# A change to a kernel

A Trainium2 kernel in raw Bass. Each change is traced through the code before it is run; then its result is given, and at the end why.

## The inputs

From the reference program:

~~~python
D_MODEL = 1024
BATCH = 1
SEQ = 1024
DEPTH = 2
CHUNK = 64
Q_BLOCK = 128
HEAD_DIM = 64
N_FOX_HEADS = D_MODEL // HEAD_DIM
FOX_WIDTH = N_FOX_HEADS * HEAD_DIM
N_DIFF_HEADS = D_MODEL // (2 * HEAD_DIM)
DIFF_QK_WIDTH = N_DIFF_HEADS * HEAD_DIM
DIFF_V_DIM = 2 * HEAD_DIM
DIFF_WIDTH = N_DIFF_HEADS * DIFF_V_DIM
N_A_LAYERS = DEPTH // 2
N_B_LAYERS = DEPTH - N_A_LAYERS
NUM_BUCKETS = 32
MAX_DISTANCE = 128
RMS_EPS = 1e-6
NEG_INF = -1e30
kernel_name = "yoco_fox_diffattn_hybrid"
_drawn_inputs = setup_inputs
def setup_inputs(seed: int = 0) -> dict:
    key = jax.random.key(seed)
    ks = jax.random.split(key, 24)
    f32 = jnp.float32
    D = D_MODEL
    a_in_cols = 4 * FOX_WIDTH + N_FOX_HEADS
    b_in_cols = 2 * DIFF_QK_WIDTH + DIFF_WIDTH
    kv_cols = 2 * DIFF_QK_WIDTH + DIFF_WIDTH
    def nrm(k, shape, scale):
        return jax.random.normal(k, shape, f32) * scale
    def gain(k, shape):
        return 1.0 + 0.05 * jax.random.normal(k, shape, f32)
    return {
        "x": jax.random.normal(ks[0], (BATCH, SEQ, D), f32),
        "a_norm": gain(ks[1], (N_A_LAYERS, D)),
        "a_w_in": nrm(ks[2], (N_A_LAYERS, D, a_in_cols), D ** -0.5),
        "a_b_f": jax.random.uniform(ks[3], (N_A_LAYERS, N_FOX_HEADS), f32, 1.0, 4.0),
        "a_q_norm": gain(ks[4], (N_A_LAYERS, HEAD_DIM)),
        "a_k_norm": gain(ks[5], (N_A_LAYERS, HEAD_DIM)),
        "a_w_out": nrm(ks[6], (N_A_LAYERS, FOX_WIDTH, D), FOX_WIDTH ** -0.5),
        "kv_norm": gain(ks[7], (D,)),
        "kv_w": nrm(ks[8], (D, kv_cols), D ** -0.5),
        "kv_k_norm": gain(ks[9], (2, HEAD_DIM)),
        "rel_bias": nrm(ks[10], (NUM_BUCKETS, 2, N_DIFF_HEADS), 0.5),
        "b_norm": gain(ks[11], (N_B_LAYERS, D)),
        "b_w_in": nrm(ks[12], (N_B_LAYERS, D, b_in_cols), D ** -0.5),
        "b_q_norm": gain(ks[13], (N_B_LAYERS, 2, HEAD_DIM)),
        "b_lam_q1": nrm(ks[14], (N_B_LAYERS, HEAD_DIM), 0.1),
        "b_lam_k1": nrm(ks[15], (N_B_LAYERS, HEAD_DIM), 0.1),
        "b_lam_q2": nrm(ks[16], (N_B_LAYERS, HEAD_DIM), 0.1),
        "b_lam_k2": nrm(ks[17], (N_B_LAYERS, HEAD_DIM), 0.1),
        "b_sub_norm": gain(ks[18], (N_B_LAYERS, DIFF_V_DIM)),
        "b_w_out": nrm(ks[19], (N_B_LAYERS, DIFF_WIDTH, D), DIFF_WIDTH ** -0.5),
    }
def setup_inputs(seed=0):
    import zlib
    import numpy as np
    out = dict(_drawn_inputs(seed))
    spreads = {}
    factors = {'a_q_norm': 6.064,
     'a_k_norm': 5.214,
     'kv_k_norm': 2.72,
     'b_q_norm': 3.099,
     'b_lam_q1': 8.0,
     'b_sub_norm': 3.406}
    for name, (base, spread) in spreads.items():
        noise = np.random.default_rng([zlib.crc32(name.encode()), seed]).standard_normal(out[name].shape)
        drawn = base * np.exp(spread * noise) if base else spread * noise
        out[name] = __import__('jax').numpy.asarray(drawn.astype(out[name].dtype))
    for name, factor in factors.items():
        out[name] = (out[name] * factor).astype(out[name].dtype)
    return out
~~~

## The kernel

This version passes the check below. Parts that the changes do not touch are left out, as marked.

~~~python
import math
from contextlib import ExitStack
import concourse.bass as bass
from concourse import mybir
P = 128
SEQ = 1024
D_MODEL = 1024
HEAD_DIM = 64
N_FOX_HEADS = D_MODEL // HEAD_DIM
N_DIFF_HEADS = D_MODEL // (2 * HEAD_DIM)
PAIRS = D_MODEL // (2 * HEAD_DIM)
TILES = SEQ // P
K_TILES = D_MODEL // P
CHUNK = 64
NUM_BUCKETS = 32
BANK = 512
OUT_CHUNKS = D_MODEL // BANK
CHUNKS_PER_LAYER = PAIRS + OUT_CHUNKS
RMS_EPS = 1e-6
NEG_INF = -1e30
SCALE = HEAD_DIM ** -0.5
LAMBDA_INIT = 0.8 - 0.6 * math.exp(-0.3)
BAND_LEN = 3 * P
REL_LEN = 2 * BAND_LEN
Q_COL, GATE_COL, K_COL, V_COL = 0, P, 2 * P, 3 * P
PAIR_LOADS = (4, 6)
BIAS_LOADS = (2, 6)
FREE = 1
SPLIT_EARLY = 6
RES_SLOTS = 2
F32 = mybir.dt.float32
F32R = mybir.dt.float32r
BF16 = mybir.dt.bfloat16
ALU = mybir.AluOpType
ACT = mybir.ActivationFunctionType
AX_X = mybir.AxisListType.X
def score_chunks(step):
    return 1 if step < BANK // P else 2
def banks_before(step):
    return sum(score_chunks(s) for s in range(step))
BANKS_PER_PAIR = banks_before(TILES)
def units(step):
    return [(c, range(4 * c, min(4 * c + 4, step + 1)), banks_before(step) + c)
            for c in range(score_chunks(step))]
def first_schedule():
    order = [("norm", 0), ("norm", 1), ("turn", 0), ("norm", 2), ("turn", 1), ("project", 0),
             ("norm", 3), ("turn", 2), ("norm", 4), ("turn", 3), ("parts", 0), ("project", 1), ("qk", 0),
             ("norm", 5), ("turn", 4), ("norm", 6), ("turn", 5), ("parts", 1), ("project", 2), ("qk", 1),
             ("norm", 7), ("turn", 6), ("turn", 7), ("parts", 2), ("project", 3), ("qk", 2), ("forget", 0)]
    for t in range(4, TILES - 1):
        order += [("parts", t - 1), ("project", t), ("qk", t - 1)]
    return order
def second_schedule():
    order = []
    for t in range(TILES):
        order.append(("out", t))
        if t >= 1:
            order.append(("norm", t - 1))
        if t >= 2:
            order.append(("turn", t - 2))
    order += [("split", 0), ("norm", 7), ("turn", 6), ("project", 0), ("turn", 7)]
    for t in range(1, TILES - 1):
        order += [("project", t), ("parts", t - 1), ("qk", t - 1)]
    return order
def encoder(nc, x, a_norm, a_w_in, a_b_f, a_q_norm, a_k_norm, a_w_out, kv_norm, kv_w,
# ... lines 66 to 68 left out
    def sb(name, shape, dt=F32):
        return ctx.enter_context(nc.sbuf_tensor(name, shape, dt))
    def sem(name):
        return ctx.enter_context(nc.semaphore(name))
    def ps(name, shape, dt=F32):
        return ctx.enter_context(nc.psum_tensor(name, shape, dt))
    x_rows = x.rearrange("b (t p) d -> (b t) p d", p=P)
    out_rows = out.rearrange("b (t p) d -> (b t) p d", p=P)
    hidden = nc.dram_tensor("hidden", [TILES, P, D_MODEL], F32).ap()
    decay_dram = nc.dram_tensor("decay_dram", [N_FOX_HEADS, SEQ], F32).ap()
    far_dram = nc.dram_tensor("far_dram", [2 * N_DIFF_HEADS, REL_LEN], F32).ap()
    band_dram = nc.dram_tensor("band_dram", [2 * N_DIFF_HEADS, P * BAND_LEN], F32).ap()
    with ctx:
# ... lines 82 to 93 left out
        gate = sb("gate", [P, TILES, P])
# ... lines 95 to 205 left out
        out_read = sem("out_read")
        rows_ready = sem("rows_ready")
# ... lines 208 to 216 left out
        def as_f32(ap):
            return ap.bitcast(F32)
        def tile_no(layer, chunk, t):
            return TILES * (chunk + CHUNKS_PER_LAYER * layer) + t
        def chunk_no(layer, chunk):
            return chunk + CHUNKS_PER_LAYER * layer
        def block_no(layer, pair, step):
            return TILES * (pair + PAIRS * layer) + step
        def bank_no(layer, pair, uses):
            return BANKS_PER_PAIR * (pair + PAIRS * layer) + uses
        def loads_until(layer, chunk):
            before = 16 * layer * (PAIR_LOADS[0] * PAIRS + OUT_CHUNKS)
            if isinstance(chunk, int) and chunk >= PAIRS:
                return before + 16 * (PAIR_LOADS[layer] * PAIRS + chunk - PAIRS + 1)
            return before + 16 * PAIR_LOADS[layer] * (chunk + 1)
        def over_pairs(eng, body):
            with eng.Fori(0, PAIRS // 2 - 1) as turn:
                for parity in range(2):
                    body(turn * 2 + parity, parity, True)
            body(PAIRS - 2, 0, True)
            body(PAIRS - 1, 1, False)
        def finished(pair, step, has_next):
            if step <= 1:
                return pair, TILES - 2 + step
            return (pair + 1, step - 2) if has_next else None
        def values_part(layer, parity, t, h):
            both = v_parts[:, parity, t, :]
            if layer:
                return both[:, h * P:(h + 1) * P]
            return both.rearrange("p (m h d) -> p m h d", m=2, h=2)[:, :, h, :]
        def value_columns(layer, bank):
            cols = bank[:, V_COL:V_COL + P]
            return cols if layer else cols.rearrange("p (m d) -> p m d", m=2)
        out_both = out_ps[:, 0:2 * P].rearrange("p (m q) -> p m q", m=2)
        out_parts = out_ps[:, :].rearrange("p (m h q) -> p m h q", m=2, h=2)
        block = ctx.enter_context(nc.Block())
        @block.sync
        def _(sp):
            def weight_sources(layer):
                if layer == 0:
                    w = a_w_in[0].rearrange("(p kt) n -> p kt n", kt=K_TILES)
                    return [(w, n * D_MODEL, P, col) for n, col in enumerate((Q_COL, K_COL, V_COL, GATE_COL))]
                wb = b_w_in[0].rearrange("(p kt) n -> p kt n", kt=K_TILES)
                wkv = kv_w.rearrange("(p kt) n -> p kt n", kt=K_TILES)
                half = N_DIFF_HEADS * HEAD_DIM
                return [(wb, 0, HEAD_DIM, Q_COL), (wb, half, HEAD_DIM, Q_COL + HEAD_DIM), (wb, 2 * half, P, GATE_COL),
                        (wkv, 0, HEAD_DIM, K_COL), (wkv, half, HEAD_DIM, K_COL + HEAD_DIM), (wkv, 2 * half, P, V_COL)]
# ... lines 264 to 275 left out
            def load_bias(layer, pair):
                if not (layer == 0 and isinstance(pair, int) and pair == 0):
                    for m in range(2):
                        sp.wait_ge(scores_read[m], FREE + bank_no(layer, pair, 0))
                for m in range(2):
                    if layer == 0:
# ... lines 282 to 294 left out
            def load_residual(layer, n):
                half, t = divmod(n, TILES)
                source = (hidden if layer else x_rows)[t][:, half * BANK:(half + 1) * BANK]
                sp.dma_start(residual[:, n % RES_SLOTS, :], source).then_inc(res_loaded[n % RES_SLOTS], 16)
            def store_rows(layer, n):
                half, t = divmod(n, TILES)
                sp.wait_ge(proj_read, tile_no(layer, PAIRS, n) + 1)
                target = (out_rows if layer else hidden)[t][:, half * BANK:(half + 1) * BANK]
                sp.dma_start(target, rows[:, t, half * BANK:(half + 1) * BANK]).then_inc(rows_stored, 16)
# ... lines 304 to 316 left out
            for n, v in enumerate((b_lam_q1, b_lam_k1, b_lam_q2, b_lam_k2)):
                sp.dma_start(lam_vec[:, n, :], v[0:1, :].broadcast_to([P, HEAD_DIM])).then_inc(consts_loaded, 16)
            sp.dma_start(forget_bias[:, :], a_b_f[0].rearrange("(h o) -> h o", o=1)).then_inc(consts_loaded, 16)
            sp.dma_start(rel_table[:, :], rel_bias.rearrange("b m h -> b (m h)")).then_inc(consts_loaded, 16)
# ... lines 321 to 356 left out
        def _(pool):
            def scale_weights(layer, chunk, k_tiles):
                pool.wait_ge(weights_loaded, loads_until(layer, chunk))
                for kt in k_tiles:
                    w = w_raw[:, kt, :]
                    if isinstance(chunk, int) and chunk >= PAIRS:
                        gain = out_gain[:, layer:layer + 1].broadcast_to([P, BANK])
                    elif layer == 0:
                        gain = w_gain[:, 0, kt:kt + 1].broadcast_to([P, BANK])
                    else:
                        w = w.rearrange("p (g n) -> p g n", g=2)
                        gain = w_gain[:, 1:3, kt:kt + 1].broadcast_to([P, 2, BANK // 2])
                    nc.gpsimd.tensor_tensor(w, w, gain, ALU.mult).then_inc(weights_scaled, 1)
            def row_inverse_rms(layer, t):
                n = TILES * layer + t
                pool.wait_ge(x_sq_ready, n + 1)
                nc.gpsimd.tensor_scalar(x_mean[:, t:t + 1], x_sq[:, t:t + 1], 1.0 / D_MODEL, RMS_EPS,
                                        ALU.mult, ALU.add).then_inc(x_mean_ready, 1)
                pool.wait_ge(x_mean_ready, n + 1)
                nc.gpsimd.tensor_tensor(x_inv[:, t:t + 1], x_mean[:, t:t + 1], neg_half[:, 0:1],
                                        ALU.pow).then_inc(x_inv_ready, 1)
            def inverse_rms(n):
                pool.wait_ge(sum_sq_ready, n + 1)
                nc.gpsimd.tensor_tensor(mean_sq[:, :], sum_sq[:, :], head_eps[:, :], ALU.add).then_inc(mean_sq_ready, 1)
                pool.wait_ge(mean_sq_ready, n + 1)
                nc.gpsimd.tensor_tensor(inv_rms[:, :], mean_sq[:, :], neg_half[:, :], ALU.pow).then_inc(inv_rms_ready, 1)
            def inverse_sub_rms(n):
                pool.wait_ge(sub_sq_ready, n + 1)
                nc.gpsimd.tensor_tensor(sub_mean[:, :], sub_sq[:, :], sub_eps[:, :], ALU.add).then_inc(sub_mean_ready, 1)
                pool.wait_ge(sub_mean_ready, n + 1)
                nc.gpsimd.tensor_tensor(sub_inv[:, :], sub_mean[:, :], neg_half[:, 0:1], ALU.pow
                                        ).then_inc(sub_inv_ready, 1)
# ... lines 389 to 404 left out
            for layer in range(2):
# ... lines 406 to 414 left out
                scale_weights(layer, 1, range(K_TILES))
                if layer == 1:
                    for m in range(2):
                        pool.wait_ge(scores_read[m], FREE + bank_no(1, 0, 0))
                    nc.gpsimd.memset(score_bias[0:CHUNK, :, SEQ - CHUNK:SEQ], NEG_INF).then_inc(mask_done, 1)
                else:
                    pool.wait_ge(out_gain_ready, 2)
                def body(pair, parity, has_next):
                    for step in range(TILES):
                        if finished(pair, step, has_next):
                            tile = finished(pair, step, has_next)
                            inverse_rms(block_no(layer, *tile))
                        if 3 <= step < 7:
                            scale_weights(layer, pair + 2, range(2 * step - 6, 2 * step - 4))
                        if layer == 1:
                            inverse_sub_rms(TILES * pair + step)
                over_pairs(pool, body)
        @block.tensor
        def _(pe):
            def project(layer, chunk, t):
                n = tile_no(layer, chunk, t)
                if not (isinstance(n, int) and n < 2):
                    pe.wait_ge(proj_read, n - 1)
                for kt in range(K_TILES):
                    if t == 0:
                        pe.wait_ge(weights_lo, K_TILES * chunk_no(layer, chunk) + kt + 1)
                    for i, (a, w) in enumerate(((act_hi, w_hi), (act_hi, w_lo), (act_lo, w_hi))):
                        mm = nc.tensor.matmul(proj_ps[t % 2][:, :], a[:, kt, t * P:(t + 1) * P], w[:, kt, :],
# ... lines 443 to 447 left out
                    yield
            def run(pieces, n=K_TILES):
                for _ in range(n):
                    next(pieces, None)
            def turn_x(layer, t):
                n = TILES * layer + t
                pe.wait_ge(x_normed, n + 1)
                x_strided = probs[:, t % 2, :].rearrange("p (f k) -> p k f", k=K_TILES)
                for b in range(2):
                    if n >= 1:
                        pe.wait_ge(xT_hi[b], n)
                        pe.wait_ge(xT_lo[b], n)
                    for i in range(4):
                        mm = nc.tensor.transpose(pT_ps[b][:, i * P:(i + 1) * P], x_strided[:, 4 * b + i, :],
                                                 ident[:, :])
                    mm.then_inc(xT_ready[b], 1)
            def turn_qk(layer, pair, t):
                n = block_no(layer, pair, t)
                pe.wait_ge(proj_read, tile_no(layer, pair, t) + 1)
                if not (isinstance(n, int) and n == 0):
                    pe.wait_ge(qkT_lo_ready, n)
                for i in range(2):
                    mm = nc.tensor.transpose(turn_ps[:, i, :], qk_normed[:, i, :], ident[:, :])
                mm.then_inc(qkT_ready, 1)
            def turn_out(layer, t, g):
                n = 2 * (TILES * layer + t) + g
                pe.wait_ge(rows_ready, block_no(layer, PAIRS - 1, t) + 1)
                if t == 0 and g == 0:
                    pe.wait_ge(qkT_lo_ready, block_no(layer, PAIRS, 0))
                if n:
                    pe.wait_ge(oT_lo, n)
                for i in range(4):
                    mm = nc.tensor.transpose(turn_ps[:, i, :], rows[:, t, (4 * g + i) * P:(4 * g + i + 1) * P],
                                             ident[:, :])
                mm.then_inc(oT_ready, 1)
            def project_out(layer, half, t):
                if half == 0:
                    pe.wait_ge(oT_lo, 2 * (TILES * layer + t) + 2)
                return project(layer, PAIRS + half, t)
            def forget_gates():
                pe.wait_ge(wf_lo_ready, K_TILES)
                pe.wait_ge(wf_padded, 2)
                for b in range(2):
                    pe.wait_ge(xT_lo[b], TILES)
                for c in range(2):
                    for kt in range(K_TILES):
                        for i, (a, w) in enumerate(((act_hi, wf_hi), (act_lo, wf_hi), (act_hi, wf_lo))):
                            mm = nc.tensor.matmul(score_ps[c][:, :], w[:, kt, :], a[:, kt, c * BANK:(c + 1) * BANK],
                                                  start=(kt == 0 and i == 0), stop=(kt == K_TILES - 1 and i == 2))
                    mm.then_inc(forget_ready, 1)
            def scores(layer, pair, parity, step, c):
                if c == 0:
                    pe.wait_ge(qkT_lo_ready, block_no(layer, pair, step) + 1)
                width = min(BANK, (step + 1) * P - c * BANK)
                for m in range(2):
                    pe.wait_ge(scores_read[m], FREE + bank_no(layer, pair, banks_before(step) + c))
                diagonal = layer == 0 and c == score_chunks(step) - 1
                for i, (a, b) in enumerate(((q_hi, k_hi), (q_hi, k_lo), (q_lo, k_hi))):
                    for m in range(2):
                        half = slice(HEAD_DIM * m, HEAD_DIM * (m + 1))
                        mm = nc.tensor.matmul(score_ps[m][:, 0:width], a[half, step * P:(step + 1) * P],
                                              b[half, parity, c * BANK:c * BANK + width],
                                              start=(i == 0), stop=(i == 2 and not diagonal))
                        if i == 2 and not diagonal:
                            mm.then_inc(scores_ready[m], 1)
                if diagonal:
                    for m in range(2):
                        nc.tensor.matmul(score_ps[m][:, width - P:width], ident_bf[:, :], causal_bf[:, :],
                                         start=False, stop=True).then_inc(scores_ready[m], 1)
            def turn_probs(layer, pair, step, c, blocks, before):
                for m in range(2):
                    if c == 0:
                        pe.wait_ge(probs_ready[m], block_no(layer, pair, step) + 1)
                    pe.wait_ge(pT_lo_ready[m], FREE + bank_no(layer, pair, before))
                    for i, kb in enumerate(blocks):
                        mm = nc.tensor.transpose(pT_ps[m][:, i * P:(i + 1) * P], probs[:, m, kb * P:(kb + 1) * P],
                                                 ident[:, :])
                    mm.then_inc(pT_ready[m], 1)
            def times_values(layer, pair, parity, step, c, blocks, before):
                if c == 0:
                    pe.wait_ge(out_read, FREE + block_no(layer, pair, step))
                for m in range(2):
                    pe.wait_ge(pT_lo_ready[m], FREE + bank_no(layer, pair, before) + 1)
                for i, kb in enumerate(blocks):
                    queries = slice(i * P, (i + 1) * P)
                    first, last = kb == 0, kb == step
                    if layer == 0:
                        for m in range(2):
                            mm = nc.tensor.matmul(out_parts[:, m, :, :], v_parts[:, parity, kb, m * P:(m + 1) * P],
                                                  pT_parts[:, m, :, queries],
                                                  start=(first and m == 0), stop=(last and m == 1))
                    else:
                        for i, (v, part) in enumerate(((0, 0), (0, 1), (1, 0))):
                            mm = nc.tensor.matmul(out_both, v_parts[:, parity, kb, v * P:(v + 1) * P],
                                                  pT_parts[:, :, part, queries],
                                                  start=(first and i == 0), stop=(last and i == 2))
                mm.then_inc(pT_used, 1)
            def turn_values(layer, pair, step):
                pe.wait_ge(outT_ready, block_no(layer, pair, step) + 1)
                for m in range(2):
                    if layer == 0:
                        mm = nc.tensor.matmul(out_ps[:, m * HEAD_DIM:(m + 1) * HEAD_DIM], outT[:, m, :],
                                              ident_pair[:, :], start=True, stop=True)
                    else:
                        mm = nc.tensor.transpose(out_ps[:, m * P:(m + 1) * P], outT[:, m, :], ident[:, :])
                mm.then_inc(out_turned, 1)
            pe.wait_ge(consts_loaded, 16 * 16)
            for n in range(2):
                nc.tensor.matmul(score_ps[n][0:2 * N_DIFF_HEADS, 0:BAND_LEN], rel_table[:, :],
                                 onehot[:, n * BAND_LEN:(n + 1) * BAND_LEN], start=True, stop=True
                                 ).then_inc(rel_ready, 1)
            pe.sem_inc(pT_used, FREE)
            pe.wait_ge(ident_done, 5)
            for layer in range(2):
                for what, t in (second_schedule() if layer else first_schedule()):
                    if what == "turn":
                        turn_x(layer, t)
                    elif what == "project":
                        for b in range(2):
                            pe.wait_ge(xT_lo[b], TILES * layer + t + 1)
                        run(project(layer, 0, t))
                    elif what == "qk":
# ... lines 570 to 574 left out
                for b in range(2):
                    pe.wait_ge(xT_lo[b], TILES * (layer + 1))
                if layer == 0:
                    pe.wait_ge(forget_step, 2)
                scores(layer, 0, 0, 0, 0)
                def body(pair, parity, has_next):
                    for step in range(TILES):
                        if step == 0:
                            pieces = project(layer, pair, TILES - 1)
                        elif has_next:
                            pieces = project(layer, pair + 1, step - 1)
                        elif step >= 3:
                            pieces = project_out(layer, 0, step - 3)
                        else:
                            pieces = iter(())
                        todo = units(step)
                        run(pieces, 1)
                        if score_chunks(step) == 2:
                            scores(layer, pair, parity, step, 1)
                        if step >= 1:
                            turn_values(layer, pair, step - 1)
                        run(pieces, 4)
                        if not has_next and step >= 2:
                            turn_out(layer, step - 2, 0)
                        turn_probs(layer, pair, step, *todo[0])
                        run(pieces, 2)
                        tile = finished(pair, step, has_next)
                        if tile:
                            turn_qk(layer, *tile)
                        else:
                            turn_out(layer, step - 2, 1)
                        for n, unit in enumerate(todo):
                            if n == len(todo) - 1:
                                if step + 1 < TILES:
                                    scores(layer, pair, parity, step + 1, 0)
                                elif has_next:
                                    scores(layer, pair + 1, 1 - parity, 0, 0)
                            times_values(layer, pair, parity, step, *unit)
# ... lines 613 to 625 left out
        def _(act):
            def split_weights(layer, chunk, k_tiles):
                n = chunk_no(layer, chunk)
                for kt in k_tiles:
                    act.wait_ge(weights_scaled, K_TILES * n + kt + 1)
                    if not (isinstance(n, int) and n == 0):
                        if kt < K_TILES - 1:
                            act.wait_ge(weights_used, (K_TILES - 1) * (n - 1) + kt + 1)
                        else:
                            act.wait_ge(proj_ready, TILES * n)
                    nc.scalar.activation(w_hi[:, kt, :], w_raw[:, kt, :], ACT.Copy).then_inc(weights_hi, 1)
            def row_squares(layer, t):
                n = TILES * layer + t
                if layer == 0:
                    act.wait_ge(x_loaded[t], 16)
                else:
                    act.wait_ge(proj_read, tile_no(0, PAIRS + 1, t) + 1)
                if n >= 2:
                    act.wait_ge(xT_ready[1], n - 1)
                nc.scalar.activation(probs[:, t % 2, :], rows[:, t, :], ACT.Square,
                                     accum_out=x_sq[:, t:t + 1]).then_inc(x_sq_ready, 1)
            def turned_x(layer, t):
                for b in range(2):
                    act.wait_ge(xT_ready[b], TILES * layer + t + 1)
                    nc.scalar.activation(act_hi[:, 4 * b:4 * b + 4, t * P:(t + 1) * P],
                                         pT_ps[b][:, :].rearrange("p (k n) -> p k n", k=4), ACT.Copy
                                         ).then_inc(xT_hi[b], 1)
            def tile_parts(layer, pair, parity, t):
                n = tile_no(layer, pair, t)
                bank = proj_ps[t % 2]
                act.wait_ge(proj_ready, n + 1)
                if not (isinstance(n, int) and n == 0):
                    act.wait_ge(proj_read, n)
                both = bank[:, :].rearrange("p (a w c) -> p a w c", a=2, w=2)[:, :, 0, :]
                nc.scalar.activation(squares[:, :, :], both, ACT.Square).then_inc(squares_ready, 1)
                nc.scalar.activation(values_part(layer, parity, t, 0), value_columns(layer, bank), ACT.Copy)
                nc.scalar.activation(gate[:, t, :], bank[:, GATE_COL:GATE_COL + P], ACT.Tanh, scale=0.5
                                     ).then_inc(tanh_ready, 1)
            def turned_qk(layer, pair, parity, t):
                act.wait_ge(qkT_ready, block_no(layer, pair, t) + 1)
                nc.scalar.activation(q_hi[:, t * P:(t + 1) * P], turn_ps[:, 0, :], ACT.Copy,
                                     scale=qk_gain[:, layer:layer + 1])
                nc.scalar.activation(k_hi[:, parity, t * P:(t + 1) * P], turn_ps[:, 1, :], ACT.Copy
                                     ).then_inc(qkT_hi_ready, 1)
            def turned_out(layer, t, g):
                act.wait_ge(oT_ready, 2 * (TILES * layer + t) + g + 1)
                nc.scalar.activation(act_hi[:, 4 * g:4 * g + 4, t * P:(t + 1) * P], turn_ps[:, :, :], ACT.Copy
                                     ).then_inc(oT_hi, 1)
            def turned_probs(layer, pair, c, blocks, before):
                width = len(blocks) * P
                act.wait_ge(pT_used, FREE + bank_no(layer, pair, before))
                for m in range(2):
                    act.wait_ge(pT_ready[m], bank_no(layer, pair, before) + 1)
                    nc.scalar.activation(pT_parts[:, m, 0, 0:width], pT_ps[m][:, 0:width], ACT.Copy
                                         ).then_inc(pT_hi_ready[m], 1)
            def forget_gates():
                act.wait_ge(forget_step, 3)
                nc.scalar.activation(forget_exp, forget_exp, ACT.Exp).then_inc(forget_act, 1)
                act.wait_ge(forget_act, 1)
                nc.scalar.activation(forget_log, forget_exp, ACT.Ln, bias=1.0).then_inc(forget_act, 1)
            for ready in pT_hi_ready:
                act.sem_inc(ready, FREE)
            for layer in range(2):
                for what, t in (second_schedule() if layer else first_schedule()):
                    if what == "norm":
# ... lines 691 to 693 left out
                        if layer == 0 and t == 4:
                            act.wait_ge(lam_step, 2)
                            nc.scalar.activation(lam_exp, lam_dot, ACT.Exp).then_inc(lam_exp_ready, 1)
                            act.wait_ge(ident_done, 5)
                            for part in (wf_hi, wf_lo):
                                zeros = ident[:, N_FOX_HEADS:].unsqueeze(1).broadcast_to(
                                    [P, K_TILES, P - N_FOX_HEADS])
                                nc.scalar.activation(part[:, :, N_FOX_HEADS:], zeros, ACT.Copy, scale=0.0
                                                     ).then_inc(wf_padded, 1)
                            act.wait_ge(wf_loaded, 16)
                            for kt in range(K_TILES):
                                nc.scalar.activation(wf_hi[:, kt, 0:N_FOX_HEADS], wf_raw[:, kt, :], ACT.Copy,
# ... lines 706 to 710 left out
                    elif what == "qk":
                        if layer == 0 and t == 0:
                            act.wait_ge(out_gain_ready, 2)
                        turned_qk(layer, 0, 0, t)
                    elif what == "forget":
# ... lines 716 to 720 left out
                def body(pair, parity, has_next):
                    for step in range(TILES):
# ... lines 723 to 726 left out
                        for m in range(2):
                            act.wait_ge(neg_max_ready, block_no(layer, pair, step) + 1)
                            row = probs[:, m, 0:(step + 1) * P]
                            nc.scalar.activation(row, row, ACT.Exp, bias=neg_max[:, m:m + 1],
# ... lines 731 to 743 left out
                        if layer == 1:
                            act.wait_ge(pT_used, FREE + bank_no(1, pair, banks_before(step) + score_chunks(step)))
                            act.wait_ge(out_turned, block_no(1, pair, step))
                            nc.scalar.activation(outT[:, :, :], out_both, ACT.Copy).then_inc(outT_ready, 1)
                over_pairs(act, body)
# ... lines 749 to 753 left out
        def _(dve):
            def split_weights(layer, chunk, k_tiles):
                for kt in k_tiles:
                    dve.wait_ge(weights_hi, K_TILES * chunk_no(layer, chunk) + kt + 1)
                    nc.vector.tensor_tensor(w_lo[:, kt, :], w_raw[:, kt, :], as_f32(w_hi[:, kt, :]),
                                            ALU.subtract).then_inc(weights_lo, 1)
            def normed_x(layer, t):
                dve.wait_ge(x_inv_ready, TILES * layer + t + 1)
                nc.vector.tensor_scalar(probs[:, t % 2, :], rows[:, t, :], x_inv[:, t:t + 1], None,
                                        ALU.mult).then_inc(x_normed, 1)
            def turned_x(layer, t):
                for b in range(2):
                    dve.wait_ge(xT_hi[b], TILES * layer + t + 1)
                    hi = act_hi[:, 4 * b:4 * b + 4, t * P:(t + 1) * P]
                    nc.vector.tensor_tensor(act_lo[:, 4 * b:4 * b + 4, t * P:(t + 1) * P],
                                            pT_ps[b][:, :].rearrange("p (k n) -> p k n", k=4), as_f32(hi),
                                            ALU.subtract).then_inc(xT_lo[b], 1)
            def tile_parts(layer, pair, parity, t):
                n = block_no(layer, pair, t)
                bank = proj_ps[t % 2]
                dve.wait_ge(squares_ready, n + 1)
                nc.vector.tensor_reduce(sum_sq[:, :], squares[:, :, :].rearrange("p a (m d) -> p (a m) d", m=2),
                                        AX_X, ALU.add).then_inc(sum_sq_ready, 1)
                dve.wait_ge(tanh_ready, n + 1)
                nc.vector.tensor_tensor(values_part(layer, parity, t, 1), value_columns(layer, bank),
                                        as_f32(values_part(layer, parity, t, 0)), ALU.subtract)
                nc.vector.scalar_tensor_tensor(out=gate[:, t, :], in0=gate[:, t, :], scalar=1.0,
                                               in1=bank[:, GATE_COL:GATE_COL + P], op0=ALU.add, op1=ALU.mult)
                dve.wait_ge(inv_rms_ready, n + 1)
                both = bank[:, :].rearrange("p (a w m d) -> p a w m d", a=2, w=2, m=2)
                for a in range(2):
                    ins = nc.vector.tensor_tensor(
                        qk_normed[:, a, :].rearrange("p (m d) -> p m d", m=2), both[:, a, 0, :, :],
                        inv_rms[:, 2 * a:2 * a + 2].unsqueeze(2).broadcast_to([P, 2, HEAD_DIM]), ALU.mult)
                ins.then_inc(proj_read, 1)
            def turned_qk(layer, pair, parity, t):
                dve.wait_ge(qkT_hi_ready, block_no(layer, pair, t) + 1)
                nc.vector.scalar_tensor_tensor(
                    out=q_lo[:, t * P:(t + 1) * P], in0=turn_ps[:, 0, :], scalar=qk_gain[:, layer:layer + 1],
                    in1=as_f32(q_hi[:, t * P:(t + 1) * P]), op0=ALU.mult, op1=ALU.subtract)
                nc.vector.tensor_tensor(k_lo[:, parity, t * P:(t + 1) * P], turn_ps[:, 1, :],
                                        as_f32(k_hi[:, parity, t * P:(t + 1) * P]), ALU.subtract
                                        ).then_inc(qkT_lo_ready, 1)
            def turned_out(layer, t, g):
                dve.wait_ge(oT_hi, 2 * (TILES * layer + t) + g + 1)
                hi = act_hi[:, 4 * g:4 * g + 4, t * P:(t + 1) * P]
                nc.vector.tensor_tensor(act_lo[:, 4 * g:4 * g + 4, t * P:(t + 1) * P], turn_ps[:, :, :],
                                        as_f32(hi), ALU.subtract).then_inc(oT_lo, 1)
            def add_residual(layer, half, t):
                n = TILES * half + t
                dve.wait_ge(proj_ready, tile_no(layer, PAIRS + half, t) + 1)
                loads = OUT_CHUNKS * TILES // RES_SLOTS * layer + n // RES_SLOTS + 1
                dve.wait_ge(res_loaded[n % RES_SLOTS], 16 * loads)
                nc.vector.tensor_tensor(rows[:, t, half * BANK:(half + 1) * BANK], proj_ps[t % 2][:, :],
                                        residual[:, n % RES_SLOTS, :], ALU.add).then_inc(proj_read, 1)
            def biased_scores(layer, pair, step, c):
                first = SEQ - (step + 1) * P if layer else 0
                if step == 0:
                    before = 16 * layer * BIAS_LOADS[0] * PAIRS
                    dve.wait_ge(bias_loaded, before + 16 * BIAS_LOADS[layer] * (pair + 1))
                width = min(BANK, (step + 1) * P - c * BANK)
                for m in range(2):
                    dve.wait_ge(scores_ready[m], bank_no(layer, pair, banks_before(step) + c + 1))
                nc.vector.memset(wait_carrier[:, c:c + 1], 0.0)
                for m in range(2):
                    nc.vector.tensor_tensor_reduce(
                        out=probs[:, m, c * BANK:c * BANK + width], in0=score_ps[m][:, 0:width],
                        in1=score_bias[:, m, first + c * BANK:first + c * BANK + width],
                        scale=1.0, scalar=-3.0e38, op0=ALU.add, op1=ALU.max,
                        accum_out=row_max[:, m, c:c + 1]).then_inc(scores_read[m], 1)
            def negated_max(layer, pair, step):
                chunks = score_chunks(step)
                for m in range(2):
                    dve.wait_ge(scores_read[m], FREE + bank_no(layer, pair, banks_before(step) + chunks))
                nc.vector.tensor_reduce(neg_max[:, :], row_max[:, :, 0:chunks], AX_X, ALU.max,
                                        negate=True).then_inc(neg_max_ready, 1)
            def turned_probs(layer, pair, c, blocks, before):
                width = len(blocks) * P
                for m in range(2):
                    dve.wait_ge(pT_hi_ready[m], FREE + bank_no(layer, pair, before) + 1)
                    nc.vector.tensor_tensor(pT_parts[:, m, 1, 0:width], pT_ps[m][:, 0:width],
                                            as_f32(pT_parts[:, m, 0, 0:width]), ALU.subtract
                                            ).then_inc(pT_lo_ready[m], 1)
            def add_parts(layer, pair, step):
                dve.wait_ge(probs_ready[1], block_no(layer, pair, step) + 1)
                nc.vector.reciprocal(row_inv[:, :], row_sum[:, :]).then_inc(row_inv_ready, 1)
                if layer == 0:
                    dve.wait_ge(pT_used, FREE + bank_no(layer, pair, banks_before(step) + score_chunks(step)))
                    nc.vector.tensor_reduce(outT[:, :, :], out_parts.rearrange("p m h q -> p m q h"), AX_X,
                                            ALU.add).then_inc(outT_ready, 1)
            def fox_output(pair, step):
                n = block_no(0, pair, step)
                dve.wait_ge(out_turned, n + 1)
                dve.wait_ge(row_inv_ready, n + 1)
                for m in range(2):
                    nc.vector.scalar_tensor_tensor(
                        out=rows[:, step, bass.ds(pair * P + HEAD_DIM * m, HEAD_DIM)],
                        in0=out_ps[:, m * HEAD_DIM:(m + 1) * HEAD_DIM], scalar=row_inv[:, m:m + 1],
                        in1=gate[:, step, HEAD_DIM * m:HEAD_DIM * (m + 1)], op0=ALU.mult, op1=ALU.mult
                        ).then_inc(rows_ready if m == 0 else out_read, 1)
            def diff_output(pair, step):
                n = block_no(1, pair, step)
                k = TILES * pair + step
                dve.wait_ge(row_inv_ready, n + 1)
                nc.vector.tensor_tensor(inv_lambda[:, :], row_inv[:, 1:2], neg_lambda[:, :], ALU.mult
                                        ).then_inc(inv_lambda_ready, 1)
                dve.wait_ge(out_turned, n + 1)
                nc.vector.tensor_scalar(head_work[:, 0, :], out_ps[:, 0:P], row_inv[:, 0:1], None,
                                        ALU.mult).then_inc(inv_lambda_ready, 1)
                dve.wait_ge(inv_lambda_ready, 2 * k + 2)
                nc.vector.scalar_tensor_tensor(
                    out=head_mix[:, :], in0=out_ps[:, P:2 * P], scalar=inv_lambda[:, 0:1],
                    in1=head_work[:, 0, :], op0=ALU.mult, op1=ALU.add).then_inc(out_read, 1)
                dve.wait_ge(out_read, FREE + n + 1)
                nc.vector.tensor_tensor_reduce(
                    out=head_work[:, 1, :], in0=head_mix[:, :], in1=head_mix[:, :], scale=1.0,
                    scalar=0.0, op0=ALU.mult, op1=ALU.add, accum_out=sub_sq[:, 0:1]).then_inc(sub_sq_ready, 1)
            def diff_normed(pair, step):
                dve.wait_ge(sub_inv_ready, TILES * pair + step + 1)
                nc.vector.scalar_tensor_tensor(
                    out=rows[:, step, bass.ds(pair * P, P)], in0=head_mix[:, :],
                    scalar=sub_inv[:, 0:1], in1=gate[:, step, :], op0=ALU.mult, op1=ALU.mult
                    ).then_inc(rows_ready, 1)
            def constants():
                dve.wait_ge(consts_loaded, 16 * 16)
                nc.vector.memset(out_gain[:, 0:1], 0.5)
                nc.vector.tensor_scalar(out_gain[:, 1:2], raw_gain[:, 4:5],
                                        0.5 * (1.0 - LAMBDA_INIT) * math.sqrt(P), None, ALU.mult)
                for layer in range(2):
                    nc.vector.scalar_tensor_tensor(
                        out=qk_gain[:, layer:layer + 1], in0=raw_gain[:, 2 * layer:2 * layer + 1],
                        scalar=SCALE * HEAD_DIM, in1=raw_gain[:, 2 * layer + 1:2 * layer + 2],
                        op0=ALU.mult, op1=ALU.mult).then_inc(out_gain_ready, 1)
                for n in range(2):
                    nc.vector.tensor_tensor_reduce(
# ... lines 889 to 908 left out
            def forget_gates():
                nc.vector.memset(forget_ones, 1.0)
                for c in range(2):
                    dve.wait_ge(forget_ready, c + 1)
                    nc.vector.tensor_scalar(forget_z[:, c * BANK:(c + 1) * BANK], score_ps[c][0:N_FOX_HEADS, :],
                                            forget_bias[:, 0:1], None, ALU.add).then_inc(forget_step, 1)
                dve.wait_ge(forget_step, 2)
                nc.vector.scalar_tensor_tensor(out=forget_exp, in0=forget_z, scalar=-1.0, in1=forget_z,
                                               op0=ALU.mult, op1=ALU.min).then_inc(forget_step, 1)
            def decay_sums():
                dve.wait_ge(forget_act, 2)
                nc.vector.scalar_tensor_tensor(out=forget_z, in0=forget_z, scalar=0.0, in1=forget_log, op0=ALU.min,
                                               op1=ALU.subtract).then_inc(forget_step, 1)
                dve.wait_ge(forget_step, 4)
                nc.vector.tensor_tensor_scan(decay, forget_ones, forget_z, 0.0, ALU.mult, ALU.subtract
                                             ).then_inc(forget_step, 1)
            for ready in (*scores_read, *pT_lo_ready, out_read):
                dve.sem_inc(ready, FREE)
            for layer in range(2):
                for what, t in (second_schedule() if layer else first_schedule()):
                    if what == "norm":
                        normed_x(layer, t)
                        if layer == 0 and t == 1:
                            split_weights(0, 0, range(K_TILES))
                        if layer == 0 and t == 3:
                            constants()
                        if layer == 0 and t == 4:
                            forget_weights()
                    elif what == "turn":
                        turned_x(layer, t)
                    elif what == "parts":
# ... lines 940 to 948 left out
                    if layer == 0 and (what, t) == ("qk", 3):
                        decay_sums()
                if layer == 1:
                    dve.wait_ge(rows_stored, 16 * OUT_CHUNKS * TILES)
                    dve.wait_ge(mask_done, 1)
                biased_scores(layer, 0, 0, 0)
                output = diff_output if layer else fox_output
                def body(pair, parity, has_next):
                    for step in range(TILES):
                        if score_chunks(step) == 2:
                            biased_scores(layer, pair, step, 1)
                        negated_max(layer, pair, step)
                        if step >= 1:
                            output(pair, step - 1)
                        done = finished(pair, step, has_next)
                        done_parity = parity if step <= 1 else 1 - parity
                        if done:
                            tile_parts(layer, done[0], done_parity, done[1])
                        elif step >= 4:
                            add_residual(layer, 0, step - 4)
                        if layer == 1 and step >= 1:
                            diff_normed(pair, step - 1)
                        if step == 0:
                            split_weights(layer, pair + 1, range(SPLIT_EARLY))
                        if not has_next and step >= 2:
                            turned_out(layer, step - 2, 0)
                        for n, unit in enumerate(units(step)):
                            turned_probs(layer, pair, *unit)
                            if n == 0 and done:
                                turned_qk(layer, done[0], done_parity, done[1])
                            elif n == 0:
                                turned_out(layer, step - 2, 1)
                        if step == 0:
                            split_weights(layer, pair + 1, range(SPLIT_EARLY, K_TILES))
                        if step + 1 < TILES:
                            biased_scores(layer, pair, step + 1, 0)
                        elif has_next:
                            biased_scores(layer, pair + 1, 0, 0)
                        add_parts(layer, pair, step)
                    output(pair, TILES - 1)
                    if layer == 1:
                        diff_normed(pair, TILES - 1)
# ... lines 991 to 1013 left out
_INS = ["x", "a_norm", "a_w_in", "a_b_f", "a_q_norm", "a_k_norm", "a_w_out", "kv_norm", "kv_w", "kv_k_norm",
        "rel_bias", "b_norm", "b_w_in", "b_q_norm", "b_lam_q1", "b_lam_k1", "b_lam_q2", "b_lam_k2",
        "b_sub_norm", "b_w_out"]
def kernel(**inputs):
# ... lines 1018 to 1023 left out
    args = [nc.dram_tensor(name, a.shape, mybir.dt.from_np(a.dtype), kind="ExternalInput").ap()
            for name, a in arrays.items()]
    result = nc.dram_tensor("out_dram", (1, SEQ, D_MODEL), F32, kind="ExternalOutput").ap()
# ... lines 1027 to 1030 left out
~~~

## The check

Each version is built for the chip and then run in the instruction-level simulator with its race detector on. The run must end, and the outputs must be finite and agree with the reference within bounds. A version can fail by a data race, a semaphore race, a deadlock, NaN or inf, wrong values, a read of memory that it has not written, or a refusal by the build. The simulator fills memory that was never written with NaN and refuses most reads of bytes that still belong to an earlier tile. The race detector takes semaphore waits and drains, with what follows from them, as order. Queue order serves between TensorE's matmuls and transposes, except in the row-tile case below; on another engine it does not order a compute instruction's write after an earlier compute instruction's read, whatever the distance. It also counts as data races, when nothing orders them, two engines on one PSUM bank and 32-partition quadrant, reads included; two matmuls from different row tiles of one tiling mode into one bank and quadrant; and two Pool instructions in which different Q7 cores both read or both write the same 16 partitions, the cores being counted from each operand's start partition. A wait on an engine's compute instruction covers its earlier compute instructions. Most reads of SBUF or PSUM bytes last written under another tensor's name are refused, padding included.

## Change 1, to the kernel above

~~~diff
--- before.py
+++ after.py
@@ -26,6 +26,7 @@
 PAIR_LOADS = (4, 6)
 BIAS_LOADS = (2, 6)
 FREE = 1
+GATES_FREE = TILES
 SPLIT_EARLY = 6
 RES_SLOTS = 2
 F32 = mybir.dt.float32
@@ -239,6 +240,11 @@
             if step <= 1:
                 return pair, TILES - 2 + step
             return (pair + 1, step - 2) if has_next else None
+        def wait_out_read(eng, layer, pair, step):
+            if layer == 0:
+                eng.wait_ge(rows_ready, GATES_FREE + block_no(0, pair, step))
+            else:
+                eng.wait_ge(out_read, FREE + TILES * pair + step)
         def values_part(layer, parity, t, h):
             both = v_parts[:, parity, t, :]
             if layer:
@@ -471,7 +477,7 @@
                 mm.then_inc(qkT_ready, 1)
             def turn_out(layer, t, g):
                 n = 2 * (TILES * layer + t) + g
-                pe.wait_ge(rows_ready, block_no(layer, PAIRS - 1, t) + 1)
+                pe.wait_ge(rows_ready, GATES_FREE + block_no(layer, PAIRS - 1, t) + 1)
                 if t == 0 and g == 0:
                     pe.wait_ge(qkT_lo_ready, block_no(layer, PAIRS, 0))
                 if n:
@@ -525,7 +531,7 @@
                     mm.then_inc(pT_ready[m], 1)
             def times_values(layer, pair, parity, step, c, blocks, before):
                 if c == 0:
-                    pe.wait_ge(out_read, FREE + block_no(layer, pair, step))
+                    wait_out_read(pe, layer, pair, step)
                 for m in range(2):
                     pe.wait_ge(pT_lo_ready[m], FREE + bank_no(layer, pair, before) + 1)
                 for i, kb in enumerate(blocks):
@@ -591,13 +597,14 @@
                         run(pieces, 1)
                         if score_chunks(step) == 2:
                             scores(layer, pair, parity, step, 1)
+                        run(pieces, 2)
                         if step >= 1:
                             turn_values(layer, pair, step - 1)
-                        run(pieces, 4)
+                        run(pieces, 2)
                         if not has_next and step >= 2:
                             turn_out(layer, step - 2, 0)
                         turn_probs(layer, pair, step, *todo[0])
-                        run(pieces, 2)
+                        run(pieces, 3 if step >= 4 else 2)
                         tile = finished(pair, step, has_next)
                         if tile:
                             turn_qk(layer, *tile)
@@ -659,6 +666,7 @@
                 both = bank[:, :].rearrange("p (a w c) -> p a w c", a=2, w=2)[:, :, 0, :]
                 nc.scalar.activation(squares[:, :, :], both, ACT.Square).then_inc(squares_ready, 1)
                 nc.scalar.activation(values_part(layer, parity, t, 0), value_columns(layer, bank), ACT.Copy)
+                act.wait_ge(rows_ready, GATES_FREE + block_no(layer, pair, t) - TILES + 1)
                 nc.scalar.activation(gate[:, t, :], bank[:, GATE_COL:GATE_COL + P], ACT.Tanh, scale=0.5
                                      ).then_inc(tanh_ready, 1)
             def turned_qk(layer, pair, parity, t):
@@ -836,6 +844,7 @@
                                             ).then_inc(pT_lo_ready[m], 1)
             def add_parts(layer, pair, step):
                 dve.wait_ge(probs_ready[1], block_no(layer, pair, step) + 1)
+                wait_out_read(dve, layer, pair, step)
                 nc.vector.reciprocal(row_inv[:, :], row_sum[:, :]).then_inc(row_inv_ready, 1)
                 if layer == 0:
                     dve.wait_ge(pT_used, FREE + bank_no(layer, pair, banks_before(step) + score_chunks(step)))
@@ -846,11 +855,11 @@
                 dve.wait_ge(out_turned, n + 1)
                 dve.wait_ge(row_inv_ready, n + 1)
                 for m in range(2):
-                    nc.vector.scalar_tensor_tensor(
+                    ins = nc.vector.scalar_tensor_tensor(
                         out=rows[:, step, bass.ds(pair * P + HEAD_DIM * m, HEAD_DIM)],
                         in0=out_ps[:, m * HEAD_DIM:(m + 1) * HEAD_DIM], scalar=row_inv[:, m:m + 1],
-                        in1=gate[:, step, HEAD_DIM * m:HEAD_DIM * (m + 1)], op0=ALU.mult, op1=ALU.mult
-                        ).then_inc(rows_ready if m == 0 else out_read, 1)
+                        in1=gate[:, step, HEAD_DIM * m:HEAD_DIM * (m + 1)], op0=ALU.mult, op1=ALU.mult)
+                ins.then_inc(rows_ready, 1)
             def diff_output(pair, step):
                 n = block_no(1, pair, step)
                 k = TILES * pair + step
@@ -864,7 +873,7 @@
                 nc.vector.scalar_tensor_tensor(
                     out=head_mix[:, :], in0=out_ps[:, P:2 * P], scalar=inv_lambda[:, 0:1],
                     in1=head_work[:, 0, :], op0=ALU.mult, op1=ALU.add).then_inc(out_read, 1)
-                dve.wait_ge(out_read, FREE + n + 1)
+                dve.wait_ge(out_read, FREE + k + 1)
                 nc.vector.tensor_tensor_reduce(
                     out=head_work[:, 1, :], in0=head_mix[:, :], in1=head_mix[:, :], scale=1.0,
                     scalar=0.0, op0=ALU.mult, op1=ALU.add, accum_out=sub_sq[:, 0:1]).then_inc(sub_sq_ready, 1)
@@ -924,6 +933,7 @@
                                              ).then_inc(forget_step, 1)
             for ready in (*scores_read, *pT_lo_ready, out_read):
                 dve.sem_inc(ready, FREE)
+            dve.sem_inc(rows_ready, GATES_FREE)
             for layer in range(2):
                 for what, t in (second_schedule() if layer else first_schedule()):
                     if what == "norm":
@@ -958,22 +968,22 @@
                         if score_chunks(step) == 2:
                             biased_scores(layer, pair, step, 1)
                         negated_max(layer, pair, step)
-                        if step >= 1:
-                            output(pair, step - 1)
                         done = finished(pair, step, has_next)
                         done_parity = parity if step <= 1 else 1 - parity
                         if done:
                             tile_parts(layer, done[0], done_parity, done[1])
                         elif step >= 4:
                             add_residual(layer, 0, step - 4)
-                        if layer == 1 and step >= 1:
-                            diff_normed(pair, step - 1)
+                        if step >= 1:
+                            output(pair, step - 1)
                         if step == 0:
                             split_weights(layer, pair + 1, range(SPLIT_EARLY))
                         if not has_next and step >= 2:
                             turned_out(layer, step - 2, 0)
                         for n, unit in enumerate(units(step)):
                             turned_probs(layer, pair, *unit)
+                            if n == 0 and layer == 1 and step >= 1:
+                                diff_normed(pair, step - 1)
                             if n == 0 and done:
                                 turned_qk(layer, done[0], done_parity, done[1])
                             elif n == 0:
~~~

### Trace

1. Hunks in order.
 - `GATES_FREE = TILES`: new constant, 8.
 - `wait_out_read`: layer 0 waits on `rows_ready`, layer 1 on `out_read`.
 - `turn_out`: its `rows_ready` wait gains 8.
 - `times_values`: its `out_read` wait becomes `wait_out_read`.
 - PE body: the `pieces` runs become 1, 2, 2, then 3 or 2; `turn_values` moves after two pieces.
 - ACT `tile_parts`: new wait on `rows_ready` before the write of `gate[:, t, :]`.
 - `add_parts`: new wait before the write of `row_inv`.
 - `fox_output`: a single increment of `rows_ready`, on the second instruction; none of `out_read`.
 - `diff_output`: its `out_read` threshold uses `k` instead of `n`.
 - DVE start: `sem_inc(rows_ready, GATES_FREE)`.
 - DVE body: `output(pair, step - 1)` moves after `tile_parts`; `diff_normed(pair, step - 1)` moves into the unit loop, after the first `turned_probs`.

2. Semaphore arithmetic, `rows_ready`. Only DVE increments it: 8 at the start, then one for each `fox_output`, then one for each `diff_normed`. After layer 0 it stands at 8 + 64 = 72. Layer 0 `turn_out(0, t)` waits for 8 + 56 + t + 1, which is reached by output (7, t). For t = 7 that is 72. In layer 1 the wait is 8 + 120 + t + 1, and `diff_normed(7, t)` brings the count to 72 + 56 + t + 1, the same number. Counts agree.

3. Semaphore arithmetic, `out_read`. It is incremented by FREE = 1 and then only by `diff_output`. Layer 1 block k waits for 1 + k, met once block k - 1 was mixed. `diff_output` waits `FREE + k + 1` after its own increment. Agreement holds.

4. Does layer 1's first `times_values` still wait for layer 0's last read of `out_ps`? Its `out_read` threshold is 1, met from the start. PE has however already passed `turn_out(0, 7, g)` for layer 0, whose wait is 72, and 72 comes from the second instruction of `fox_output(7, 7)`. A wait on an engine's compute instruction covers its earlier compute instructions, so both reads of `out_ps` are ordered. The single increment on `ins` also covers the first half of `rows`. Closed.

5. `gate` in layer 0. ACT's wait for tile (pair, t) is 8 + 8·pair + t - 8 + 1 = 8·pair + t + 1.
 - Pair 0, t = 0..7: thresholds 1..8, met by the initial 8; nothing earlier reads `gate`.
 - Pair 1, t = 0: threshold 9, reached by output (0, 0).
 - Last, pair 7, t = 7: threshold 64, reached by output (6, 7).
 
 Can ACT wait on an output that DVE has not yet reached? At body step s ≥ 2 the tile is (pair + 1, s - 2). DVE issues output (pair, s - 2) at step s - 1, ahead of the matching `tile_parts`. At step 0 the tile is (pair, 6), whose predecessor was output at step 7 of the earlier pair. At step 1 it is (pair, 7), whose predecessor was the tail `output(pair, TILES - 1)`. No cycle here.

6. `row_inv` in layer 0. `add_parts(s)` writes it after `wait_out_read(dve, 0, pair, s)`, threshold 8 + b, where b is the block number. Output b - 1 was issued earlier in the same DVE step. That orders the write after the last read, and the wait can be met. In layer 1 threshold 1 + k comes from `diff_output(s - 1)`'s mix, behind both reads of `row_inv`. At (0, 0) the last reader was `fox_output(7, 7)`; DVE has since waited on `proj_ready` for the out projection, which depends on `turn_out`'s wait for 72. Closed.

7. PE body in layer 0. For middle step 4 the runs before `turn_qk` total 1 + 2 + 2 + 3 = 8 pieces; for step 1 they total 7, as before. The code after the unit loop is partly left out. Moving `turn_values` after two more pieces asks whether those pieces need something behind `turn_values`: `project` waits only for `proj_read >= n - 1`. At step s the tile is (pair + 1, s - 1), so parts through (pair + 1, s - 3) are needed, done by DVE at step s - 1. No cycle.

8. DVE reorder in layer 0. At step s, `tile_parts` waits for `squares_ready`, `tanh_ready` and `inv_rms_ready`. The tile was projected at step s - 1. Pool in layer 0 runs only `inverse_rms` and `scale_weights` in its body, so `inverse_rms` follows `sum_sq_ready` with nothing of `output` in front of it. Its `scale_weights` for steps 3 to 6 waits for `weights_loaded`, through loading lines left out but not moved by the diff. Layer 0 holds on the printed lines.

9. DVE reorder in layer 1, where Pool has one more duty. Its body, unchanged:
 - `inverse_rms(block_no(layer, *tile))` if a tile finishes;
 - `scale_weights` for steps 3 to 6;
 - `if layer == 1: inverse_sub_rms(TILES * pair + step)`.
 
 `inverse_sub_rms(n)` begins with `pool.wait_ge(sub_sq_ready, n + 1)`. The printed increment of `sub_sq_ready` is at the end of `diff_output`. Pool's stream is in order, so its step 0 sequence, pair 0, is: `inverse_rms(64 + 6)`, then a wait for `sub_sq_ready >= 1`. Only then does step 1 start, with `inverse_rms(64 + 7)`.

10. DVE in layer 1, pair 0.
 - Step 0: `finished` gives (0, 6). `tile_parts` raises `sum_sq_ready`, Pool answers with `inv_rms_ready` = 71, DVE proceeds. No output at step 0.
 - Step 1: `finished` gives (0, 7). `tile_parts(1, 0, parity, 7)` now comes first. It raises `sum_sq_ready` to 72, then reaches `dve.wait_ge(inv_rms_ready, n + 1)` with n = 71, needing 72.
 - Only after it returns comes `output(pair, 0)`, that is `diff_output(0, 0)`, which would raise `sub_sq_ready` to 1.
 
 Pool meanwhile stands at `sub_sq_ready >= 1`, in front of the instruction that would raise `inv_rms_ready` to 72. DVE needs Pool's `inverse_rms(71)`; Pool needs DVE's `diff_output(0, 0)`. Neither can go on.

11. Could anything break this cycle? `inv_rms_ready` reaching 72 early would need Pool to run `inverse_rms(71)` before the body. Its `sum_sq_ready >= 72` wait is met only by DVE's step 1, and `finished(0, 1)` already assigns that tile to Pool's step 1. A spare `sub_sq_ready` would break the one-for-one match between `inverse_sub_rms` and `diff_output`. Pool lines 389 to 404 and 406 to 414 are left out, but the diff touches neither. Before the change `output(pair, step - 1)` stood ahead of `tile_parts`, so `sub_sq_ready` rose first and Pool moved on.

12. Remaining place: the moved `diff_normed`. It waits `sub_inv_ready >= 8·pair + step`, from Pool's `inverse_sub_rms(step - 1)`. It comes after `diff_output(step - 1)` in DVE's stream and adds no cycle of its own, but is never reached at step 1.

13. Weighing. Layer 0's new accesses (`gate`, `row_inv`, `out_ps`) are closed by the `rows_ready` thresholds, so no race is found ahead of layer 1. The cycle in steps 9 and 10 holds on every schedule, since both streams block on waits in program order. The forecast is a hang in layer 1, pair 0, step 1.

Verdict before the run: it deadlocks (chance of passing: 3 in 100).

### Result

The version deadlocked.

~~~text
DeadlockException: Deadlock detected!
simulate(): machine quiescent with 13 timeline(s) still parked — deadlock:
  Core 0: DVE waits for PL, PL waits for DVE.
  The program has branches, so an instruction said to be still to come may never run.
  Core 0: DVE is stuck at I-11994 (TensorTensor, kernel.py:793): inv_rms_ready (Sem147) is 71 and must be >= 72. PL I-778 (TensorTensor, kernel.py:388) adds 1 on each pass of its loop, and PL is stuck in that loop at I-784; 25 more instructions would add to it.
  Core 0: PL is stuck at I-784 (TensorTensor, kernel.py:391): sub_sq_ready (Sem173) is 0 and must be >= 1. DVE I-13930 (ISA, kernel.p
~~~

## Trying a fix

Step 10 found this fault. DVE's line is `inv_rms_ready` 71 against 72, from `tile_parts(1, 0, parity, 7)`; Pool's is `sub_sq_ready` 0 against 1, from `inverse_sub_rms(0)`. The message is cut after `kernel.p`. Pool's order must follow DVE's new order.

~~~diff
--- before.py
+++ after.py
@@ -431,8 +431,10 @@
                             tile = finished(pair, step, has_next)
                             inverse_rms(block_no(layer, *tile))
+                        if layer == 1 and step >= 1:
+                            inverse_sub_rms(TILES * pair + step - 1)
                         if 3 <= step < 7:
                             scale_weights(layer, pair + 2, range(2 * step - 6, 2 * step - 4))
-                        if layer == 1:
-                            inverse_sub_rms(TILES * pair + step)
+                    if layer == 1:
+                        inverse_sub_rms(TILES * pair + TILES - 1)
                 over_pairs(pool, body)
         @block.tensor
~~~

Pool now answers `tile_parts` at step s before it waits for `diff_output(s - 1)`, as DVE issues them, and takes block 7 after the loop, matching DVE's tail. Eight calls per pair remain, and `scale_weights` still follows the same sub-norm call. The `gate`, `head_mix` and `sub_inv` waits recount cleanly. The remaining risk is layer 1 code not yet reached, including left-out ACT and PE lines; passing is likely. Chance of passing: 85 in 100.

The patched version passed the check.

The pass confirms that Pool's new order, which differs from the old one in layer 1 only, meets DVE's in the simulator with its race detector; the patched version was not run on a chip. The patch cures the fault and takes back no line of the change. It adds no wait, only moves eight calls per pair on Pool, seven within the loop and one behind it. The forecast's remaining risk in left-out code did not materialise.

## Why change 1 failed

DVE and Pool each run their own stream in order, so a wait holds back everything behind it, including the instruction that the other engine needs; the code and the message both show this. Before the change DVE issued `output` ahead of `tile_parts`, which fed Pool first. A chip would hang too: the debugging-hangs page of the Trainium skill lists unsatisfiable semaphore waits as a cause.

The trace in hindsight. Steps 9 and 10 decided it, and the message confirms their counts. Two steps have a false statement. Step 6: "Output b - 1 was issued earlier in the same DVE step" fails at step 0, where block b - 1 is step 7 of the preceding pair, issued by the tail `output(pair, TILES - 1)`; the order it needed still holds. Step 7: "`project` waits only for `proj_read >= n - 1`" leaves out the printed `pe.wait_ge(weights_lo, ...)` at `t == 0`; DVE issues the `split_weights` of `pair + 1` at step 0 and PE first needs them at step 1, so no cycle comes from that wait. The deadlock settles step 11's doubt that something left out might break the cycle. Steps 4, 7 and 8 rested partly on left-out lines; the patched version's pass shows no fault there.

To carry over. When a block is moved in one engine's stream, list the semaphores that it and the blocks it passes raise and wait for. Then check, on every path through the code, that no wait of one engine now stands in front of an increment which another engine needs before it can let that wait pass.
